# A change to a kernel

A Trainium2 kernel in Tile. Each change is traced through the code before it is run; then its result is given, and at the end why.

## The inputs

From the reference program:

~~~python
D_MODEL = 1024
BATCH = 1
SEQ = 1024
DEPTH = 2
DEC_BATCH = 8
DEC_SEQ = 8
PAST_LEN = 512
PAGE_SIZE = 128
N_META = 16
N_A_LAYERS = DEPTH // 2
N_B_LAYERS = DEPTH - N_A_LAYERS
H_A = 8
DK_A = D_MODEL // (2 * H_A)
DV_A = D_MODEL // H_A
CHUNK_A = 64
GATE_CAP = 15.0
H_B = 16
DH_B = D_MODEL // H_B
Q_BLOCK = 128
D_FF = -(-8 * D_MODEL // (3 * 256)) * 256
EPS = 1e-6
kernel_name = 'fox_mlstm_yoco_step'
_drawn_inputs = setup_inputs
def setup_inputs(seed: int = 0) -> dict:
    key = jax.random.key(seed)
    ks = jax.random.split(key, 32)
    f32 = jnp.float32
    n_pages = PAST_LEN // PAGE_SIZE
    n_phys = (DEC_BATCH * n_pages * 5) // 4
    HK, HV, HD = H_A * DK_A, H_A * DV_A, H_B * DH_B
    def nrm(k, shape, scale=1.0):
        return jax.random.normal(k, shape, f32) * scale
    def gain(k, shape):
        return 1.0 + 0.05 * jax.random.normal(k, shape, f32)
    page_table = jax.random.permutation(ks[8], n_phys)[:DEC_BATCH * n_pages].reshape(DEC_BATCH, n_pages).astype(jnp.int32)
    return {
        'x_prompt': nrm(ks[0], (BATCH, SEQ, D_MODEL)),
        'x_sample': nrm(ks[1], (DEC_BATCH, DEC_SEQ, D_MODEL)),
        'state_C': nrm(ks[2], (N_A_LAYERS, DEC_BATCH, H_A, DK_A, DV_A), 0.5),
        'state_n': nrm(ks[3], (N_A_LAYERS, DEC_BATCH, H_A, DK_A), 0.5),
        'state_m': nrm(ks[4], (N_A_LAYERS, DEC_BATCH, H_A)),
        'cache_k': nrm(ks[5], (n_phys, PAGE_SIZE, H_B, DH_B)),
        'cache_v': nrm(ks[6], (n_phys, PAGE_SIZE, H_B, DH_B)),
        'cache_logf': jax.nn.log_sigmoid(3.0 + nrm(ks[7], (n_phys, PAGE_SIZE, H_B))),
        'page_table': page_table,
        'meta_tokens': nrm(ks[9], (N_META, D_MODEL)),
        'norm_a': gain(ks[10], (N_A_LAYERS, D_MODEL)),
        'w_in_a': nrm(ks[11], (N_A_LAYERS, D_MODEL, 2 * HK + 2 * HV + 2 * H_A), D_MODEL ** -0.5),
        'b_ig_a': nrm(ks[12], (N_A_LAYERS, H_A), 0.5),
        'b_fg_a': 3.0 + nrm(ks[13], (N_A_LAYERS, H_A), 0.5),
        'mh_norm_a': gain(ks[14], (N_A_LAYERS, H_A, DV_A)),
        'w_out_a': nrm(ks[15], (N_A_LAYERS, HV, D_MODEL), HV ** -0.5),
        'norm_kv': gain(ks[16], (D_MODEL,)),
        'w_kvf': nrm(ks[17], (D_MODEL, 2 * HD + H_B), D_MODEL ** -0.5),
        'b_fg_b': 3.0 + nrm(ks[18], (H_B,), 0.5),
        'k_norm_b': gain(ks[19], (DH_B,)),
        'norm_b': gain(ks[20], (N_B_LAYERS, D_MODEL)),
        'w_qo_b': nrm(ks[21], (N_B_LAYERS, D_MODEL, HD + D_MODEL), D_MODEL ** -0.5),
        'q_norm_b': gain(ks[22], (N_B_LAYERS, DH_B)),
        'w_out_b': nrm(ks[23], (N_B_LAYERS, HD, D_MODEL), HD ** -0.5),
        'norm_ffn': gain(ks[24], (DEPTH, D_MODEL)),
        'w_gate_up': nrm(ks[25], (DEPTH, D_MODEL, 2 * D_FF), D_MODEL ** -0.5),
        'w_down': nrm(ks[26], (DEPTH, D_FF, D_MODEL), D_FF ** -0.5),
        'norm_final': gain(ks[27], (D_MODEL,)),
    }
def setup_inputs(seed=0):
    import zlib
    import numpy as np
    out = dict(_drawn_inputs(seed))
    spreads = {}
    factors = {'cache_logf': 2.945, 'norm_b': 8.0, 'q_norm_b': 8.0}
    for name, (base, spread) in spreads.items():
        noise = np.random.default_rng([zlib.crc32(name.encode()), seed]).standard_normal(out[name].shape)
        drawn = base * np.exp(spread * noise) if base else spread * noise
        out[name] = __import__('jax').numpy.asarray(drawn.astype(out[name].dtype))
    for name, factor in factors.items():
        out[name] = (out[name] * factor).astype(out[name].dtype)
    return out
~~~

## The kernel

This version passes the check below. Parts that the changes do not touch are left out, as marked.

~~~python
from contextlib import ExitStack
from itertools import chain
import concourse.bass as bass
import concourse.tile as tile
from concourse import mybir
from concourse.masks import make_identity
F32 = mybir.dt.float32
F32R = mybir.dt.float32r
I32 = mybir.dt.int32
AF = mybir.ActivationFunctionType
ALU = mybir.AluOpType
AX = mybir.AxisListType
PSUM = bass.MemoryType.PSUM
DRAM = bass.MemoryType.DRAM
P = 128
# ... lines 16 to 19 left out
NM = 16
SEQ = 1024
T0 = NS + NM
T = T0 + SEQ
NP = NM + SEQ
TT = [(0, T0)] + [(T0 + P * i, T0 + P * (i + 1)) for i in range(SEQ // P)]
NT = len(TT)
# ... lines 27 to 31 left out
HA, DK, DV = 8, 64, 128
# ... lines 33 to 50 left out
LAYERS = (Columns(NM, 0), Columns(0, NM))
# ... lines 52 to 58 left out
        self.both = [(cut(slots[2 + i]), cut(slots[6 + i])) for i in range(4)]
# ... lines 60 to 69 left out
    def sums(self, x, engine=None):
# ... lines 71 to 82 left out
class TwoNorms:
    def __init__(self, net, H, a, g, pp, Tx):
        self.net, self.y1, self.y2, self.g, self.pp, self.T = net, H[a], H[a + 1], g, pp, Tx
        self.x, self.s, self.r = net.X[a + 1], a + 1, net.nr
        self.lo, self.hi = slice(0, 4), slice(4, 8)
# ... lines 88 to 105 left out
    def second_a(self):
        lo, hi, y2 = self.lo, self.hi, self.y2
        self.net.nc.scalar.copy(self.T[1][0], self.y1[:, self.lo])
        self.sub(y2[:, lo], y2[:, hi], y2[:, lo])
    def second_b(self):
        net = self.net
        net.nc.scalar.copy(self.x[0][:, self.lo], self.y2[:, self.lo])
# ... lines 113 to 115 left out
    def second_c(self):
        for z, t in enumerate(self.t2):
            self.net.nc.scalar.copy(self.T[2][0][:, 2 * z : 2 * z + 2], t)
        self.low(self.x[1][:, self.lo], self.y2[:, self.lo], self.x[0][:, self.lo])
    def second_d(self):
        for z, t in enumerate(self.t2):
            self.low(self.T[2][1][:, 2 * z : 2 * z + 2], t, self.T[2][0][:, 2 * z : 2 * z + 2])
        self.net.nc.scalar.copy(self.x[0][:, self.hi], self.y2[:, self.hi])
    def third_a(self):
        for z, t in enumerate(self.t2):
            ks = slice(4 + 2 * z, 6 + 2 * z)
# ... lines 127 to 129 left out
    def third_c(self):
        self.net.nc.scalar.copy(self.T[4][0], self.y1[:, self.hi])
# ... lines 132 to 141 left out
class Net:
    def __init__(self, ctx, tc, I, O):
        self.ctx, self.tc, self.nc, self.I, self.O = ctx, tc, tc.nc, I, O
# ... lines 145 to 152 left out
    def mm3(self, ps, sh, sl, mh, ml, first, last):
        mm = self.nc.tensor.matmul
        mm(ps, sh, mh, start=first, stop=False)
        mm(ps, sh, ml, start=False, stop=False)
        mm(ps, sl, mh, start=False, stop=last)
    def consts(self):
        nc, I = self.nc, self.I
# ... lines 160 to 162 left out
        self.ident = c.tile([P, P], F32, name="ident")
        make_identity(nc, self.ident)
# ... lines 165 to 173 left out
        with self.pool("g0") as gp, self.pool("g0p", space=PSUM) as pp:
# ... lines 175 to 178 left out
            nc.tensor.transpose(ps, rows, self.ident[:8, :8])
            nc.vector.tensor_copy(self.gain[:, G_A : G_A + 8], ps)
    def gains(self, rows):
        nc, I = self.nc, self.I
        for at, src, n in (
            (G_F, I["norm_ffn"].rearrange("l d -> (l d)"), 16), (G_KV, I["norm_kv"], 8), (G_B, I["norm_b"][0], 8),
            (G_FIN, I["norm_final"], 8), (G_MH, I["mh_norm_a"][0].rearrange("h d -> (h d)"), 8),
        ):
# ... lines 187 to 190 left out
    def load_w(self, pieces, g=None, nk=KT, keep=None, later=None, to=None):
# ... lines 192 to 212 left out
        if g is None:
            nc.scalar.copy(hi, raw)
# ... lines 215 to 223 left out
    def split(self, src, hi, lo):
        self.nc.scalar.copy(hi, src)
# ... lines 226 to 258 left out
        at = [(w, k) for w, a, b in zip(parts, ks, ks[1:]) for k in range(b - a)]
# ... lines 260 to 268 left out
    def place(self, nm):
        self.turn[nm] += 1
        SL = self.cols.SL
        a = ("ns", "nq", "nf").index(nm) * 2 * SL + self.turn[nm] % 2 * (SL if nm != "nf" else 4)
        return self.sq[:, a : a + (SL if nm != "nf" else 4)]
    def add_sq(self, H, t, m, sp, x, late=KT - 1):
# ... lines 275 to 294 left out
    def root(self, t, pp, **kw):
# ... lines 296 to 303 left out
        f = self.place("nf")[:NR]
        nc.scalar.activation(f[:, :NC], ps[:NR, :NC], AF.Sqrt, scale=1.0 / D, bias=self.eps[:NR])
        return [ps, f]
    def diag(self, st):
# ... lines 308 to 311 left out
        nc.vector.tensor_tensor(out=d, in0=self.ident[:NR, :NR].unsqueeze(1).broadcast_to([NR, NC, NR]),
                                in1=f[:, :NC].unsqueeze(2).broadcast_to([NR, NC, NR]), op=ALU.mult)
        st.append(d)
    def spread(self, st, r):
# ... lines 316 to 318 left out
        nc.scalar.copy(r, ps[:, :SL])
# ... lines 320 to 324 left out
    def norm_jobs(self, H, t, g, r, pp=None):
# ... lines 326 to 328 left out
        def scaled(z):
            ks = slice(2 * z, 2 * z + 2)
# ... lines 331 to 338 left out
            nc.scalar.copy(xh[:, ks], y)
        def low(z):
            ks = slice(2 * z, 2 * z + 2)
            nc.vector.tensor_tensor(out=xl[:, ks], in0=ys.pop(z), in1=xh[:, ks].bitcast(F32), op=ALU.subtract)
        def product(k):
            if k < KT:
                y = ys[k] = pp.tile([P, 512], F32, name=self.uid("npy"), tag="n")[:, :SL]
                nc.vector.tensor_tensor(out=y, in0=H[t][:, k], in1=r, op=ALU.mult)
                nc.scalar.copy(xh[:, k], y)
# ... lines 348 to 361 left out
    def run(self):
        nc, tc, I, O, ctx = self.nc, self.tc, self.I, self.O, self.ctx
# ... lines 364 to 368 left out
        with ExitStack() as c1:
# ... lines 370 to 373 left out
            with ExitStack() as c2:
                vp = c2.enter_context(self.pool("vH"))
                vt = vp.tile([P, NT * HA * (DV + 1)], F32, name="vA")
                heads = self.phase_a(vt)
                SL = self.cols.SL
                H = [vt[:, KT * a : KT * b].rearrange("p (k n) -> p k n", k=KT) for a, b in self.cols.TS]
                raws = [tuple(vt[:, b : b + KT * P].rearrange("p (k n) -> p k n", k=KT) for b in (a, a + KT * P))
                        for a in (0, KT * SL)]
                self.nr = vt[:, KT * T : KT * T + SL]
                self.w2 = vt[:, :1024].rearrange("p (k n) -> p k n", k=2)
# ... lines 384 to 409 left out
    def mlp(self, H, raws, w, l, heads=None, cb=None):
# ... lines 411 to 414 left out
        self.sums = {}
        with self.pool(self.uid("nsp")) as sp, self.pool(self.uid("npp"), bufs=2, space=PSUM) as pn:
            self.ny = lambda nm: sp.tile([P, 2, SL], F32, name=nm, tag="ny", bufs=3)
# ... lines 418 to 420 left out
            self.sq = sp.tile([P, 4 * SL + 8], F32, name=f"sq{l}")
            self.turn = {"ns": 0, "nq": 0, "nf": 0}
# ... lines 423 to 428 left out
            with ExitStack() as c:
                fixed.enter_context(self.tc.manual_schedule(engines={E.PE}))
                wp = c.enter_context(self.pool(self.uid("wo")))
                pp = c.enter_context(self.pool(self.uid("po"), bufs=4, space=PSUM))
# ... lines 433 to 458 left out
                def unit(t, m, x):
                    ps = pp.tile([P, 512], F32, name=self.uid("pops"), tag="po")
# ... lines 461 to 468 left out
                    self.add_sq(H, t, m, sp, x, KT - 1 if t < 2 else KT - 3)
# ... lines 470 to 540 left out
            with cw if not cb else ExitStack(), turned:
                each = lambda t, m, x: self.add_sq(H, t, m, sp, x, KT - 4)
# ... lines 543 to 554 left out
def values_a(self, v, kp, gates, w_in, c3):
    nc, I = self.nc, self.I
# ... lines 557 to 562 left out
    with ExitStack() as cw, self.pool("ppA0", bufs=4, space=PSUM) as pp:
# ... lines 564 to 566 left out
        rr, ss = (xr.tile([P, NT], F32, name=nm, bufs=1) for nm in ("rr", "ss"))
# ... lines 568 to 618 left out
        def high(i):
            nc.scalar.copy(xh[:, :, TT[i][0] : TT[i][1]], hr[i][0][:, :, : size(i)])
        def low(i):
            at = slice(*TT[i])
# ... lines 623 to 635 left out
        def turn(i):
            n = size(i)
            for g in range(2):
                ps = xps[i, g] = tp.tile([P, 4, P], F32, name=self.uid("xps"), tag="xps")
                for k in range(4):
                    f = 4 * g + k
                    nc.tensor.transpose(ps[:, k, :n], xin[i][:n, f * P : (f + 1) * P], self.ident[:n, :n])
        def halves(i):
            n, (t0, t1) = size(i), TT[i]
            for g in range(2):
                ks = slice(4 * g, 4 * g + 4)
# ... lines 647 to 653 left out
        def squares(i):
            n = size(i)
            x = xin.pop(i)[:n]
            nc.scalar.activation(x, x, AF.Square, accum_out=ss[:n, i : i + 1])
            nc.scalar.activation(rr[:n, i : i + 1], ss[:n, i : i + 1], AF.Sqrt, scale=1.0 / D, bias=self.eps[:n])
# ... lines 659 to 674 left out
        for i in range(NT + LAG):
# ... lines 676 to 705 left out
            if i == 7:
                ps = tp.tile([P, 4, P], F32, name="gpsF", tag="xps").rearrange("p a b -> p (a b)")
                nc.tensor.transpose(ps[:, : NG - G_F], rows, self.ident[: NG - G_F, : NG - G_F])
# ... lines 709 to 738 left out
        after = None
# ... lines 740 to 771 left out
def phase_a(self, vt):
    nc, I, O = self.nc, self.I, self.O
# ... lines 774 to 777 left out
    v = lambda i: vt[:, i * HA * (DV + 1) : (i + 1) * HA * (DV + 1)].rearrange("p (h d) -> p h d", h=HA)
# ... lines 779 to 876 left out
    nc, I = self.nc, self.I
# ... lines 878 to 889 left out
def cache_prep(self, lp, cs, lt, on, pp, tag):
    nc = self.nc
    ps = pp.tile([P, 512], F32, name="csps", tag=tag)
    for n in range(NPG):
        nc.tensor.transpose(ps[:, n * P : n * P + P], lp[:, n].rearrange("p b h -> p (b h)"), self.ident)
    nc.scalar.activation(lt, ps, AF.Copy, scale=-1.0)
    nc.gpsimd.memset(on, 1.0)
    nc.vector.tensor_tensor_scan(cs, on, lt, 0.0, ALU.mult, ALU.add)
    nc.vector.tensor_copy(self.clast, cs[:, PAST - 1 : PAST])
    for q in range(NQ):
        nc.gpsimd.dma_start(self.csE.rearrange("b (h q) k -> q b h k", q=NQ)[q].rearrange("b h k -> (b h) k"), cs)
@_add(Net)
def rec_prep(self, kp, gates, rp, pp):
    nc, I, O = self.nc, self.I, self.O
    tm, den, ssq = self.fin
    if True:
# ... lines 906 to 935 left out
        nc.gpsimd.affine_select(out=cap0[:, NS:], in_=cap0[:, NS:], compare_op=ALU.is_ge, fill=NEG, base=-NS,
                                pattern=[[0, NM]], channel_multiplier=1)
# ... lines 938 to 947 left out
        if True:
# ... lines 949 to 955 left out
            for dst, src in ((li, gates[:, :, :8]), (lf, lf_)):
                yield
                for q in range(3):
# ... lines 959 to 962 left out
                    for i in range(i0, i0 + 3):
                        t0, t1 = TT[i]
                        nc.tensor.transpose(ps[:, t0 - base : t1 - base], src[: t1 - t0, i, :],
                                            self.ident[: t1 - t0, : t1 - t0])
                    nc.scalar.copy(dst[:, base:end], ps[:, : end - base])
# ... lines 968 to 973 left out
            for s in range(NB):
                c = slice(s * NQ, (s + 1) * NQ)
# ... lines 976 to 1002 left out
            for g in ((0,), (1, 2, 3, 4), (5, 6, 7, 8)):
                L = TT[g[0]][1] - TT[g[0]][0]
                ps = pp.tile([P, 4, 104], F32, name=self.uid("tps"), tag="r")
                for x, i in enumerate(g):
                    nc.tensor.transpose(ps[:L, x], stk[:, TT[i][0] : TT[i][1]], self.ident[:104, :104])
# ... lines 1008 to 1016 left out
def recurrence(self, kp, rec, v, qkD, fill, gate):
    nc, I, O = self.nc, self.I, self.O
# ... lines 1019 to 1025 left out
    C = self.C
    E = mybir.EngineType
    with ExitStack() as cr, self.pool("recAp", bufs=2, space=PSUM) as pp:
# ... lines 1029 to 1034 left out
        with self.pool("sampA") as sp:
            R = self.chunk_load(0, r0, *args)
            N = dict(eb=r0.tile([P, HA, P], F32, name="eb1", tag="eb", bufs=2))
            self.first_load(R, sp)
# ... lines 1039 to 1043 left out
            self.first_queries(R, sp)
# ... lines 1045 to 1050 left out
            self.chunk_out(0, R, r0, *args, den, ssq, f, sp)
            ahead = r0.tile([P, HA, P], F32, name="eb2", tag="eb", bufs=2)
            nc.gpsimd.dma_start(ahead, eD[:, TT[2][0] : TT[2][1]].partition_broadcast(P))
            self.first_states(R, sp, pp, v, wcS, bm, f, self.decay_steps(1, N, tm, cap), N)
# ... lines 1055 to 1110 left out
def last_state(self, C, pp, rp):
    nc, O = self.nc, self.O
    for a in range(2):
        cs = C[a * 64 : a * 64 + 64]
        nc.gpsimd.dma_start(O["p_C"][0, 0, a::2].rearrange("j k v -> k j v"), cs[:, :, :DV])
# ... lines 1116 to 1119 left out
    nc.tensor.transpose(ps[:4, :], n, self.ident)
# ... lines 1121 to 1145 left out
def first_load(self, R, sp):
    nc, I = self.nc, self.I
    W = 4 * 96 + 16
    qq = sp.tile([P, 512 + 2 * W], F32, name="qq")
    R["q2"] = qq[:, :512].rearrange("p (j z t) -> p j z t", z=2, t=NS)
    R["qms"] = [qq[:, 512 + z * W : 512 + z * W + W] for z in range(2)]
    R["y"] = [sp.tile([P, 2, DV], F32, name=f"y{g}") for g in range(4)]
    R["km"] = [sp.tile([T0, HA, 2, DK], F32, name="km0"),
               qq[:T0, : HA * P].rearrange("p (h a k) -> p h a k", h=HA, a=2)]
    R["jk"] = sp.tile([P, DV], F32, name="jk0")
    C0 = R["C0"] = sp.tile([P, 4, HA, DV + 1], F32, name="C0")
    n0 = R["n0"] = sp.tile([32, 2, DK], F32, name="n0")
# ... lines 1158 to 1163 left out
def first_sums(self, R, pp):
    nc = self.nc
    ps = pp.tile([P, 512], F32, name="n0p", tag="sps")
    nc.tensor.transpose(ps[:, :32], R["n0"].rearrange("p a k -> p (a k)"), self.ident[:32, :32])
# ... lines 1168 to 1183 left out
def chunk_scores(self, i, R, rp, pp, kp, C, v, qkD, eD, wD, tm, f):
# ... lines 1185 to 1188 left out
    for j in range(4):
        for g in range(2):
            r = slice(g * 64, g * 64 + 64)
# ... lines 1192 to 1199 left out
def chunk_keys(self, i, R, pp, tm):
# ... lines 1201 to 1204 left out
    for j in range(4):
        nc.tensor.transpose(kps[:L, j, :], qk[:, 4 + j, :L], self.ident)
# ... lines 1207 to 1211 left out
def first_queries(self, R, sp):
# ... lines 1213 to 1222 left out
def chunk_state(self, i, R, pp, kp, C, v, qkD, eD, wD, tm, wcP, f):
    nc = self.nc
    Cn, Cw = C[i % 2], C[2]
    s = slice(NS, T0) if i == 0 else slice(0, P)
    for z in range(2):
        js = slice(2 * z, 2 * z + 2)
# ... lines 1229 to 1233 left out
        if i == 0:
            nc.scalar.copy(Cn[:, js, :], ps)
# ... lines 1236 to 1241 left out
def chunk_out(self, i, R, rp, pp, kp, C, v, qkD, eD, wD, tm, den, ssq, f, sp=None, exp=None, then=None, between=None, after=None):
# ... lines 1243 to 1245 left out
    at, qw = R["eb"], R["qw"]
    W = 96
    nps = []
    def done(ps, g, hs):
        hx = slice(hs[0], hs[0] + 3, 2)
        nc.vector.tensor_copy(den[:L, i, hx], ps[:L, :, DV])
        if i == 0:
            y = R["y"][g]
            nc.scalar.copy(y[:L], ps[:L, :, :DV])
# ... lines 1255 to 1257 left out
        else:
            nc.scalar.copy(v(i)[:L, hx, :DV], ps[:L, :, :DV])
    new = lambda g: pp.tile([P, 2, DV + 1], F32, name=f"nps{i}{g}", tag="nps")
    def carried(ps, first):
        for x in range(2):
            for a in range(2):
                r, j = slice(a * 64, a * 64 + 64), x if first else 2 + x
                nc.tensor.matmul(ps[a][:L, x, :], qw[r, j, :], Cp[r, j, :], start=(first and x == 0),
                                 stop=(not first and x == 1), skip_group_check=True)
    if i == 0:
        for g, hs in enumerate(((0, 2), (4, 6), (1, 3), (5, 7))):
            f(4)
            ps = new(g)
            for x, h in enumerate(hs):
# ... lines 1272 to 1274 left out
                for a in range(2):
                    rr = slice(a * 64, a * 64 + 64)
# ... lines 1277 to 1322 left out
def first_states(self, R, sp, pp, v, wcS, bm, f, steps, N):
    nc, O = self.nc, self.O
    C0 = R["C0"]
    for j in range(4):
# ... lines 1327 to 1334 left out
        for h in range(HA):
            ps = pp.tile([P, DV + 1], F32, name=f"cs{j}{h}", tag="cps")
# ... lines 1337 to 1350 left out
    nn = sp.tile([P, 32], F32, name="nnS")
    nc.vector.tensor_copy(nn, C0[:, :, :, DV].rearrange("p j h -> p (j h)"))
    ps = pp.tile([P, P], F32, name="nnp", tag="cps")
    nc.tensor.transpose(ps[:32, :], nn, self.ident)
# ... lines 1355 to 1360 left out
def norm_heads(self, t, v, rp):
    nc = self.nc
    tm, den, ssq = self.fin
    g = slice(3 * t, 3 * t + 3)
# ... lines 1365 to 1382 left out
def gate_head(self, t, h, v, og, pp, tag):
# ... lines 1384 to 1388 left out
    for i in GRP[t]:
        t0, t1 = TT[i]
        nc.tensor.transpose(ps[:, t0 - g0 : t1 - g0], v(i)[: t1 - t0, h, :DV], self.ident[: t1 - t0, : t1 - t0])
# ... lines 1392 to 1395 left out
def ffn(self, H, l, weights, order, TA, pn, pair, each, early, end=None):
    nc, I = self.nc, self.I
# ... lines 1398 to 1406 left out
    with self.pool(f"ffn{l}") as fp, self.pool(f"ffnp{l}", space=PSUM) as pp:
# ... lines 1408 to 1416 left out
        bank = lambda nm: pp.tile([P, 512], F32, name=self.uid(nm), tag="d", bufs=6)
# ... lines 1418 to 1421 left out
        class Unit:
# ... lines 1423 to 1452 left out
            def m1_out(u, h):
                u.c[h] = place()
                nc.scalar.copy(u.c[h], u.ps[h, 1])
# ... lines 1456 to 1496 left out
        sums = [(j, c) for j in range(NC) for c in range(0, 512, P)]
# ... lines 1498 to 1522 left out
        runs = (((0, 1), range(7)),) if each else (((0, 1), range(5)), ((0,), (5, 6)), ((1,), (5, 6)))
# ... lines 1524 to 1614 left out
        with fixed(E.DVE, E.Activation):
# ... lines 1616 to 1676 left out
            tail = None if each else Tail(self, fp, bank, pn, fs0[:, 1024:])
# ... lines 1678 to 1686 left out
            def square(t, m):
# ... lines 1688 to 1690 left out
                elif t > 1:
                    tail.square(t, m)
# ... lines 1693 to 1695 left out
            for i, (hs, z, c) in enumerate(seq if each else seq[:-2]):
# ... lines 1697 to 1712 left out
                for m, h in [(m, h) for h in hs for m in range(4)] if apart else [(m, h) for m in range(4) for h in hs]:
                    ms = slice(m * P, m * P + P)
# ... lines 1715 to 1747 left out
                if not each and i == len(seq) - 4:
                    tail.gains()
                if not each and i == len(seq) - 3:
                    tail.second()
# ... lines 1752 to 1768 left out
            else:
                tail.finish(acc, [(wpart[i], hpart[i, 1]) for i in range(len(seq) - 2, len(seq))])
class Tail:
    def __init__(self, net, fp, bank, pn, place):
        self.net, self.bank, self.pn = net, bank, pn
        self.TT, self.TS = net.cols.TT, net.cols.TS
        self.at = self.TT[DONE[3][0]][0]
# ... lines 1776 to 1802 left out
    def turn(self, ps, i, k):
        self.net.nc.tensor.transpose(ps[:, k % 4 * P : k % 4 * P + P], self.net.H[:, k, slice(*self.TT[i])], self.net.ident)
# ... lines 1805 to 1845 left out
        sums = (self.sum, self.last)
# ... lines 1847 to 1850 left out
def final(self, t, fp, pools):
# ... lines 1852 to 1857 left out
    def turn(t0, t1, ps):
        for g in range(2):
            ps.append(pn.tile([P, 512], F32, name=self.uid("fin"), tag="n"))
            for k in range(4):
                nc.tensor.transpose(ps[g][: t1 - t0, k * P : k * P + P], self.H[:, 4 * g + k, t0:t1], self.ident)
    as_out = lambda g, a: a.rearrange("p (k n) -> p k n", k=out[g].shape[1])
    for i in DONE[t]:
# ... lines 1865 to 1879 left out
        for g in range(2):
            gs = slice(g * 512, g * 512 + 512)
# ... lines 1882 to 1889 left out
def first_values(self, H, pp, pn, begin):
# ... lines 1891 to 1894 left out
    for tiles in ((0, 1), (5,), (2, 3), (4,), (6, 7), (8,)):
        vs = self.ny(f"vf{tiles[0]}").rearrange("p k t -> p (k t)")[:, :512].rearrange("p (i d) -> p i d", i=2)
        for z, i in enumerate(tiles):
# ... lines 1898 to 1908 left out
            nc.scalar.copy(vs[:m, z], ps[:m, :256])
# ... lines 1910 to 1924 left out
        self.value_rows(vs[:, : len(tiles)], tiles[0], slice(0, 256))
# ... lines 1926 to 1945 left out
def value_scratch(self):
    scr = lambda n, s: self.dram.tile(s, F32, name=n)
    self.vD = scr("vD", [NP, D])
    self.vsD = scr("vsD", [NS, D])
@_add(Net)
def value_rows(self, t, i0, cs):
    O = self.O
    n = t.shape[1]
    flat = lambda a: a.rearrange("t h d -> t (h d)")
    for po, so in ((flat(O["p_v"][0]), flat(O["s_v"].rearrange("b t h d -> (b t) h d"))), (self.vD, self.vsD)):
        if i0 == 0:
            self.nc.gpsimd.dma_start(so[:, cs], t[:NS, 0, :])
            self.nc.gpsimd.dma_start(po[:NM, cs], t[NS:T0, 0, :])
        a = max(i0, 1)
        self.nc.gpsimd.dma_start(po[NM + (a - 1) * P : NM + (i0 + n - 1) * P, cs].rearrange("(i p) d -> p i d", p=P),
                                 t[:, a - i0 :, :])
@_add(Net)
def phase_b(self, ys, w7, cb):
    nc, I, O = self.nc, self.I, self.O
# ... lines 1965 to 1973 left out
    with self.pool("fb", bufs=2) as fp, self.pool("fbp", bufs=2, space=PSUM) as pp:
# ... lines 1975 to 1984 left out
        def out_rows(t, po, so, cs):
            nc.gpsimd.dma_start(so[:, cs], t[:NS, 0, :])
            nc.gpsimd.dma_start(po[:NM, cs], t[NS:T0, 0, :])
            nc.gpsimd.dma_start(po[NM:, cs].rearrange("(i p) d -> p i d", p=P), t[:, 1:, :])
        flat = lambda a: a.rearrange("t h d -> t (h d)")
        for c in (3, 1, 2):
            vs = fp.tile([P, NT, 256], F32, name=f"vst{c}", tag="vst")
            def evac(i, m, ps):
                nc.scalar.copy(vs[:m, i, :], ps[:m, :256])
                if c == 3:
                    nc.scalar.copy(lf[:m, i, :], ps[:m, 256:272])
            self.tm_proj([wkv[:, D + 256 * c : D + 256 * c + (272 if c == 3 else 256)]], G_KV, pp, "b", 4, evac,
                         parts=self.v3 if c == 3 else ())
            cs = slice(256 * c, 256 * c + 256)
            self.value_rows(vs, 0, cs)
# ... lines 2000 to 2009 left out
        for w, g, gi, dst, dstS in ((wkv, G_KV, 0, self.kD, self.kS), (wqo, G_B, 1, self.qD, self.qS)):
            gcol = gc[:, gi : gi + 1]
            for c in range(4):
                raw = fp.tile([P, NT, 256], F32, name=self.uid("raw"), tag="raw")
                nc.gpsimd.memset(raw[NS:, 0, :], 0.0)
                ss = fp.tile([P, NT, 4], F32, name=self.uid("ss"), tag="ss")
                nc.gpsimd.memset(ss, 1.0)
                def evac(i, m, ps):
                    nc.scalar.copy(raw[:m, i, :], ps[:m, :256])
                    sq = fp.tile([P, 256], F32, name=self.uid("sqb"), tag="sqb")
                    nc.scalar.activation(sq[:m], ps[:m, :256], AF.Square)
                    nc.vector.tensor_reduce(out=ss[:m, i, :], in_=sq[:m].rearrange("p (h d) -> p h d", d=DH),
                                            op=ALU.add, axis=AX.X)
                def turn(q, v4, c=c, raw=raw, gi=gi, gcol=gcol, dst=dst, dstS=dstS):
                    for hp in range(2):
# ... lines 2025 to 2028 left out
                        for i in GRP[q]:
                            t0, t1 = TT[i]
                            nc.tensor.transpose(ps[:, t0 - g0 : t1 - g0], raw[: t1 - t0, i, hp * P : hp * P + P],
                                                self.ident[: t1 - t0, : t1 - t0])
# ... lines 2033 to 2049 left out
                    if gi == 0 and q == 2:
                        out_rows(raw, flat(O["p_k"][0]), flat(O["s_k"].rearrange("b t h d -> (b t) h d")),
                                 slice(256 * c, 256 * c + 256))
                def then(q, raw=raw, ss=ss, turn=turn):
                    qs = slice(3 * q, 3 * q + 3)
                    nc.scalar.activation(ss[:, qs], ss[:, qs], AF.Sqrt, scale=1.0 / DH, bias=self.eps)
                    nc.vector.reciprocal(ss[:, qs], ss[:, qs])
                    v4 = raw[:, qs, :].rearrange("p i (h d) -> p (i h) d", d=DH)
                    nc.vector.tensor_tensor(out=v4, in0=v4, in1=ss[:, qs, :].rearrange(
# ... lines 2059 to 2072 left out
    with self.pool("spp") as sp, self.pool("sp2", bufs=2) as s2, self.pool("gb", bufs=3) as fp, \
# ... lines 2074 to 2092 left out
        with self.tc.manual_schedule(engines={mybir.EngineType.PE}):
            self.attend_sample(sk, sp, s2, pp, cq, ncn, masks, ys, gates())
# ... lines 2095 to 2098 left out
def forget(self, lf):
    nc, I, O = self.nc, self.I, self.O
    with self.pool("fg") as fp, self.pool("fgp", bufs=1, space=PSUM) as pp:
# ... lines 2102 to 2107 left out
        nc.gpsimd.dma_start(O["p_logf"][0, :NM], lf[NS:T0, 0, :])
        nc.gpsimd.dma_start(O["p_logf"][0, NM:].rearrange("(i p) h -> p i h", p=P), lf[:, 1:, :])
        yield
        lt = fp.tile([HB, T], F32, name="ltB")
        for q in range(3):
            ps = pp.tile([HB, 512], F32, name=f"fgps{q}", tag="fg")
            g0, g1 = TG[q]
            for i in GRP[q]:
                t0, t1 = TT[i]
                nc.tensor.transpose(ps[:, t0 - g0 : t1 - g0], lf[: t1 - t0, i, :], self.ident[: t1 - t0, : t1 - t0])
            nc.scalar.activation(lt[:, g0:g1], ps[:, : g1 - g0], AF.Copy, scale=-1.0)
        on = fp.tile([HB, NP], F32, name="onB")
# ... lines 2120 to 2125 left out
        for i in range(8):
            nc.tensor.transpose(ps[:, i, :], cn[:, NM + i * P : NM + (i + 1) * P], self.ident[:HB, :HB])
# ... lines 2128 to 2141 left out
def sample_prep(self, sp):
    nc, I, O = self.nc, self.I, self.O
    ln = sp.tile([P, NQ], F32, name="csn")
# ... lines 2145 to 2147 left out
    on = sp.tile([P, NQ], F32, name="cson")
    nc.gpsimd.memset(on, 1.0)
    cn = sp.tile([P, NQ], F32, name="cscn")
# ... lines 2151 to 2156 left out
    cq = sp.tile([P, NB], F32, name="cqS")
    ncn = sp.tile([P, NB, NS], F32, name="ncn")
    cnew = sp.tile([P, NB, NQ], F32, name="cnew")
# ... lines 2160 to 2177 left out
def sample_masks(self, sp):
    nc = self.nc
    dm = sp.tile([P, 4, DH], F32, name="dm")
# ... lines 2181 to 2188 left out
    for z in range(2):
        q = sp.tile([P, 8, 32], F32, name=f"qb{z}")
# ... lines 2191 to 2208 left out
def attend_sample(self, sk, sp, s2, pp, cq, ncn, masks, Y, fill):
    nc, I, O = self.nc, self.I, self.O
# ... lines 2211 to 2213 left out
    vn = sp.tile([NS, D], F32, name="vnS")
# ... lines 2215 to 2219 left out
    def load(b):
# ... lines 2221 to 2231 left out
        for z in range(2):
            r = slice(z * 64, z * 64 + 64)
# ... lines 2234 to 2237 left out
    def turn(b, n):
        R = rows[b]
        kT = R["kT", n] = early.pop(0) if early else s2.tile([P, 8, PAGE], F32, name=f"kT{b}{n}", tag="kT")
        for g in range(2):
            pk = pp.tile([P, 4, P], F32, name=f"ktp{b}{n}{g}", tag="kt")
            for j in range(4):
                nc.tensor.transpose(pk[:, j, :], R["kp"][n][:, (4 * g + j) * P : (4 * g + j + 1) * P], self.ident)
            (nc.scalar.copy if g else nc.vector.tensor_copy)(kT[:, 4 * g : 4 * g + 4, :], pk)
# ... lines 2246 to 2267 left out
    def turn_p(b):
        R = rows[b]
        s, pn = R["s"], R["pn"]
        pt = R["pt"] = s2.tile([P, 5, P], F32, name=f"ptS{b}", tag="ptS", bufs=1)
        ps = pp.tile([P, 4, P], F32, name=f"ptp{b}", tag="kt")
        for n in range(NPG):
            nc.tensor.transpose(ps[:, n, :], s[:, n * P : n * P + P], self.ident)
        nc.scalar.copy(pt[:, :4, :], ps)
        nc.tensor.transpose(pn[:NS, 64 : 64 + P], s[:, PAST:], self.ident)
        nc.vector.tensor_copy(pt[:NS, 4, :], pn[:NS, 64 : 64 + P])
    def product(b):
        R = rows[b]
        pt = R["pt"]
        po = R["po"] = pp.tile([P, 512], F32, name=f"po{b}", tag="po", bufs=1)
        for n in range(NPG + 1):
            for c in range(4):
                src, m = (R["vp"][n], P) if n < NPG else (vn, NS)
                nc.tensor.matmul(po[32 * c : 32 * c + 32, :256], pt[:m, n, 32 * c : 32 * c + 32],
                                 src[:, 256 * c : 256 * c + 256], start=(n == 0), stop=(n == NPG))
        od = s2.tile([P, 4, DH], F32, name=f"od{b}", tag="od", bufs=1)
        nc.vector.scalar_tensor_tensor(out=od, in0=po[:, :256].rearrange("p (x d) -> p x d", x=4), scalar=R["r"],
# ... lines 2289 to 2291 left out
    def out(b):
        po = rows[b]["po"]
        bs = slice(b * NQ, (b + 1) * NQ)
        nc.tensor.transpose(po[:DH, 256 : 256 + P], rows[b]["o1"], self.ident)
        ov = po[:DH, 256 : 256 + P].rearrange("d (j z q) -> d j z q", z=2, q=NQ)
# ... lines 2297 to 2314 left out
        if x == NB:
            f(4)
            turn_p(b)
            f(3)
            product(b)
            f(3)
            out(b)
            break
        load(x)
        f(2)
        turn(x, 0)
        f(2)
        turn(x, 1)
        f(2)
        turn_p(b)
        f(3)
        score(x, 0)
        product(b)
        score(x, 1)
        f(2)
        turn(x, 2)
        f(2)
        out(b)
        turn(x, 3)
        f(3)
        score(x, 2)
        score(x, 3)
        new_keys(x)
    for _ in fill:
        pass
KSPLIT = {1: (144,), 2: (272,), 3: (400,), 4: (272, 256), 5: (400, 256), 6: (400, 384), 7: (512, 400),
          8: (384, 384, 272)}
QG = (0, 3, 1, 2)
LEAD = 9
@_add(Net)
def attend_prompt(self, ys):
    nc, tc = self.nc, self.tc
    with self.pool("ap", bufs=1) as sp, self.pool("ap2", bufs=2) as s2, self.pool("app", bufs=2, space=PSUM) as pp:
        mask = sp.tile([P, P], F32, name="mneg")
        nc.gpsimd.memset(mask, 0.0)
        nc.gpsimd.affine_select(out=mask, in_=mask, compare_op=ALU.is_ge, fill=NEG, base=0, pattern=[[-1, P]],
                                channel_multiplier=1)
        tails = [sp.tile([P, P], F32, name=f"tail{x}") for x in range(2)]
        for x in tails:
            nc.gpsimd.memset(x, 0.0)
        w7f = [w.bitcast(F32).rearrange("p k n -> p (k n)") for w in self.w7]
        def last_gate():
            for t, (t0, t1) in enumerate(TG):
                n = t1 - t0
                ps = pp.tile([P, 1024], F32, name=f"og7{t}", tag="tp")
                xh, xl = self.XG[t]
                for k in range(KT):
                    self.mm3(ps[:, :n], *(w[:, k, :] for w in self.w7), xh[:, k, :], xl[:, k, :], k == 0, k == KT - 1)
                    yield
                s = (firstt.pop() if firstt else s2.tile([P, 2, 2, 256], F32, name=f"og7s{t}", tag="th", bufs=3)).rearrange(
                    "p a b q -> p (a b q)")
                nc.scalar.activation(s[:, :n], ps[:, :n], AF.Sigmoid)
                nc.gpsimd.dma_start(self.og2D[7, :, t0:t1], s[:, :n])
        def first_tile():
            og0 = w7f[1][:, : KT * NS].rearrange("p (k n) -> p k n", k=KT)
            nc.sync.dma_start(og0, self.og2D[:, :, :NS].rearrange("m p t -> p m t"))
            yield
            nc.vector.tensor_tensor(out=ys, in0=ys, in1=og0, op=ALU.mult)
            self.split(ys, *(x[:, :, NM:T0] for x in self.xs))
            yield
        heads = {}
        def place_k(hp, nm=None):
            if nm is None:
                return [place_k(hp, nm) for nm in ("qh", "kh", "kl", "ql")]
            return s2.tile([P, NP], F32R, name=f"{nm}_{hp}", tag=f"{nm}{hp % 2}", bufs=1)
        def place_c(hp):
            return s2.tile([P, 2, NP], F32, name=f"ncb_{hp}", tag=f"ncb{hp % 2}", bufs=1)
        def load_k(hp, e):
            kq = first.pop(hp, None) or place_k(hp)
            ncb = firstc.pop(hp) if hp in firstc else place_c(hp)
            for t, d in zip(kq, (self.qD[0], self.kD[0], self.kD[1], self.qD[1])):
                e.dma_start(t.bitcast(F32), d[hp])
            e.dma_start(ncb, self.cD[2 * hp : 2 * hp + 2].partition_broadcast(P))
            heads[hp] = (kq, ncb)
        def load_v(hp, e):
# ... lines 2395 to 2402 stand in the diff
                e.dma_start(og[g], self.og2D[hp, :, T0 + 256 * g : T0 + 256 * g + 256])
            vals[hp] = (vr, og)
        vals = {}
        more = {7: 72, 8: 200, 4: 88}
        row = lambda hp, qb, z: s2.tile([P, NM + P * qb + more.get(qb, 0)], F32, name=f"s{hp}_{qb}_{z}",
                                        tag=f"s{qb}")[:, : NM + P * qb]
        first, firstc, firsts = {}, {}, {}
        nd = s2.tile([P, 2, P], F32, name="nd0", tag="nd", bufs=4)
        firstv = [s2.tile([P, 9, P], F32, name="vr0", tag="vr")]
        firsto = [s2.tile([P, 256], F32, name="og0_0", tag="ogP", bufs=8)]
        first[1], firstc[1] = place_k(1), place_c(1)
        for qb in (6, 5, 7):
            firsts.update({(qb, z): row(0, qb, z) for z in range(2)})
        for qb in (3,):
            firsts.update({(qb, z): row(0, qb, z) for z in range(2)})
        smalls = {"sm": [P, 2, 2], "mx": [P, 2, 4], "nb": [P, 2], "r": [P, 2, 2]}
        firstm = {t: s2.tile(sh, F32, name=f"{t}f", tag=t, bufs=4) for t, sh in smalls.items()}
        firstm["rx"] = s2.tile([P, 2, 2, DH], F32, name="rxf", tag="rx")
        firstt = [s2.tile([P, 2, 2, 256], F32, name="th0", tag="th", bufs=3)]
        first[0] = [place_k(0, "qh")]
        for qb in (1, 2, 8):
            firsts.update({(qb, z): row(0, qb, z) for z in range(2)})
# ... lines 2425 to 2430 stand in the diff
            if x < len(blocks):
                hp, qb = blocks[x]
                d = diag[x] = s2.tile([P, 2, P], F32, name=f"nd{hp}_{qb}", tag="nd", bufs=4) if x else nd
                nk = NM + P * qb
                nc.gpsimd.tensor_tensor(out=d, in0=heads[hp][1][:, :, nk - P : nk],
                                        in1=mask.unsqueeze(1).broadcast_to([P, 2, P]), op=ALU.add)
        rows = {}
        def scores(hp, g):
            (qh, kh, kl, ql), ncb = heads[hp]
            sm = firstm.pop("sm", None)
            if sm is None:
                sm = s2.tile([P, 2, 2], F32, name=f"sm{hp}_{g}", tag="sm", bufs=4)
            ss = {}
            rows[hp, g] = (ss, sm)
            for u in range(2):
                qb = 2 * g + u + 1
                nk = NM + P * qb
                x = blocks.index((hp, qb))
                masked(x + 3)
                qs = slice(NM + P * (qb - 1), NM + P * qb)
                for z in range(2):
                    ss[z, u] = firsts.pop((qb, z)) if (qb, z) in firsts else row(hp, qb, z)
                mx = firstm.pop("mx", None)
                if mx is None:
                    mx = s2.tile([P, 2, 4], F32, name=f"mx{hp}_{qb}", tag="mx", bufs=4)
                at = c = 0
                for n in KSPLIT[qb]:
                    ps = [pp.tile([P, 512], F32, name=f"sp{hp}_{qb}_{c}_{z}", tag="sp", bufs=3) for z in range(2)]
                    for y, (a, b) in enumerate(((qh, kh), (qh, kl), (ql, kh))):
                        for z in range(2):
                            r = slice(z * 64, z * 64 + 64)
                            nc.tensor.matmul(ps[z][:, :n], a[r, qs], b[r, at : at + n], start=(y == 0), stop=(y == 2))
                    parts = [(0, n)] if at + n < nk else [(0, n - P), (n - P, n)]
                    for z in range(2):
                        for y, (o, e) in enumerate(parts):
                            nc.vector.tensor_tensor_reduce(
                                out=ss[z, u][:, at + o : at + e], in0=ps[z][:, o:e],
                                in1=diag[x][:, z] if y else ncb[:, z, at + o : at + e], scale=1.0,
                                scalar=mx[:, z, c + y - 1 : c + y] if c + y else NEG, op0=ALU.add, op1=ALU.max,
                                accum_out=mx[:, z, c + y : c + y + 1])
                    at += n
                    c += len(parts)
                    if at == nk:
                        nb = firstm.pop("nb", None)
                        if nb is None:
                            nb = s2.tile([P, 2], F32, name=f"nb{hp}_{qb}", tag="nb", bufs=4)
                        cq = self.cqP[:, qb - 1, 2 * hp : 2 * hp + 2]
                        nc.gpsimd.tensor_tensor(out=nb, in0=cq, in1=mx[:, :, c - 1], op=ALU.subtract)
                        nc.gpsimd.tensor_tensor(out=nb, in0=nb, in1=cq, op=ALU.subtract)
                        todo_exp.append((hp, g, ss, u, nb, sm))
                    yield
        def exps(n):
            for _ in range(n):
                _, _, ss, u, nb, sm = todo_exp.pop(0)
                for z in range(2):
                    nc.scalar.activation(ss[z, u], ss[z, u], AF.Exp, bias=nb[:, z : z + 1],
                                         accum_out=sm[:, u, z : z + 1])
        def units(hp, g):
            vr, og = vals[hp]
            ss, sm = rows[hp, g]
            tw = tails[QG.index(g) & 1]
            po = pp.tile([P, 512], F32, name=f"op{hp}_{g}", tag="op", bufs=1)
            nf = 2 * g + 1
            out = []
            for j0 in range(0, nf, 2):
                tail = j0 + 1 == nf
                hold = {}
                def turn(j0=j0, tail=tail, hold=hold):
                    pt = pp.tile([P, 2, 8, 64], F32, name=f"tp{hp}_{g}_{j0}", tag="tp")
                    th = s2.tile([P, 2, 2, 256], F32, name=f"th{hp}_{g}_{j0}", tag="th", bufs=3)
                    hold["th"] = th
                    hold["pt"] = pt
# ... lines 2503 to 2522 stand in the diff
                        rx = hold["rx"] = firstm.pop("rx") if "rx" in firstm else s2.tile(
                            [P, 2, 2, DH], F32, name=f"rx{hp}_{g}", tag="rx")
                        nc.gpsimd.tensor_copy(rx, hold["r"].unsqueeze(3).broadcast_to([P, 2, 2, DH]))
                def prod(j0=j0, tail=tail, hold=hold):
                    th = hold["th"]
                    mm = nc.tensor.matmul
                    if tail:
                        hold["rs"] = [hold["pt"][:, 0, 6:], po[:, 256:384].rearrange("p (u q) -> p u q", u=2)]
                        for u in range(2):
                            for h, x in enumerate(hold["rs"]):
                                r = slice(h * 64, h * 64 + 64)
                                mm(x[:, u], hold["rx"][r, u].rearrange("p z d -> p (z d)"), self.ident[r, r],
                                   start=(h == 0 or j0 == 0), stop=True, is_transpose=True, skip_group_check=True)
                    ds = [slice(z * 64, z * 64 + 64) for z in range(2)]
                    for x in range(1 if tail else 2):
                        for z in range(2):
                            mm(po[ds[z], :256], vr[:, j0 + x, ds[z]], th[:, x, z], start=(j0 + x == 0), stop=False)
                    if not tail:
                        return
                    for z in range(2):
                        mm(po[ds[z], P:256], vr[:, nf, ds[z]], th[:, 1, 0, z * P : z * P + P], start=False, stop=False)
# ... lines 2544 to 2550 stand in the diff
                    for h, x in enumerate(hold["rs"]):
                        yh = y.rearrange("p (u h q) -> p h u q", u=2, h=2)[:, h]
                        nc.vector.tensor_tensor(out=yh, in0=x, in1=yh, op=ALU.mult)
                    c0 = T0 + 256 * g
                    xh, xl = (x[:, hp, c0 : c0 + 256] for x in self.xs)
                    nc.gpsimd.tensor_copy(xh, y)
                    nc.gpsimd.tensor_tensor(out=xl, in0=y, in1=xh.bitcast(F32), op=ALU.subtract)
                out.append((turn, prod))
            return out
        groups = [(hp, g) for hp in range(8) for g in QG]
        nu = sum(g + 1 for _, g in groups)
        ns = sum(len(KSPLIT[2 * g + 1]) + len(KSPLIT[2 * g + 2]) for _, g in groups)
        def pieces():
            for hp, g in groups:
                if g == QG[1] and hp < 7:
                    load_k(hp + 1, nc.sync)
                yield from scores(hp, g)
        E = mybir.EngineType
        with tc.manual_schedule(engines={E.PE, E.DVE, E.Activation, E.Pool}):
            tile0 = first_tile()
            load_k(0, nc.sync)
            load_v(0, nc.sync)
            for x in range(3):
                masked(x)
            todo, gate = pieces(), last_gate()
            made = 0
            def ahead(slot):
                nonlocal made
                while made < ns and made < LEAD + slot * ns / (2 * nu):
                    next(todo, None)
                    made += 1
                    if slot == 0:
                        for _ in range(3):
                            next(gate, None)
                        exps(len(todo_exp) - 1)
            late = None
            slot = 0
            todo_exp = []
            for hp, g in groups:
                us = None
                for k in range(g + 1):
                    n = len(todo_exp)
                    ahead(slot)
                    if slot == 0:
                        for _ in gate:
                            pass
                    if us is None:
                        us = units(hp, g)
                        m = sum(x[:2] == (hp, g) for x in todo_exp)
                        if m:
                            m = max(y for y, x in enumerate(todo_exp) if x[:2] == (hp, g)) + 1
                        exps(m)
                        n = max(n - m, 0)
                    us[k][0]()
                    exps(n)
                    ahead(slot + 1)
                    if late:
                        late()
                    late = us[k][1]
                    slot += 2
                    if g == QG[1] and k == 2 and hp < 7:
                        load_v(hp + 1, nc.sync)
                if (hp, g) in groups[4:6]:
                    next(tile0)
            late()
_INS = ["x_prompt", "x_sample", "state_C", "state_n", "state_m", "cache_k", "cache_v", "cache_logf", "page_table",
        "meta_tokens", "norm_a", "w_in_a", "b_ig_a", "b_fg_a", "mh_norm_a", "w_out_a", "norm_kv", "w_kvf", "b_fg_b",
        "k_norm_b", "norm_b", "w_qo_b", "q_norm_b", "w_out_b", "norm_ffn", "w_gate_up", "w_down", "norm_final"]
_OUTS = [("y_prompt", (1, 1024, 1024)), ("y_sample", (8, 8, 1024)), ("p_C", (1, 1, 8, 64, 128)),
         ("p_n", (1, 1, 8, 64)), ("p_m", (1, 1, 8)), ("p_k", (1, 1040, 16, 64)), ("p_v", (1, 1040, 16, 64)),
         ("p_logf", (1, 1040, 16)), ("s_C", (1, 8, 8, 64, 128)), ("s_n", (1, 8, 8, 64)), ("s_m", (1, 8, 8)),
         ("s_k", (8, 8, 16, 64)), ("s_v", (8, 8, 16, 64)), ("s_logf", (8, 8, 16))]
def body(tc, I, O):
    with ExitStack() as ctx:
        Net(ctx, tc, I, O).run()
def kernel(**inputs):
    import numpy as _np
    import concourse.bacc as _bacc
    from concourse import mybir as _mybir
    from concourse.bass_utils import run_bass_kernel_spmd as _run
    nc = _bacc.Bacc("TRN2", target_bir_lowering=False, num_devices=1, dynamic_dma_scratch_size=4096)
    arrays, I, O = {}, {}, {}
# ... lines 2633 to 2635 left out
        I[name] = nc.dram_tensor(f"in_{name}", a.shape, _mybir.dt.from_np(a.dtype), kind="ExternalInput").ap()
# ... lines 2637 to 2642 left out
~~~

## The check

Each version is built for the chip and then run in the instruction-level simulator with its race detector on. The run must end, and the outputs must be finite and agree with the reference within bounds. A version can fail by a data race, a semaphore race, a deadlock, NaN or inf, wrong values, a read of memory that it has not written, or a refusal by the build. The simulator fills memory that was never written with NaN and refuses most reads of bytes that still belong to an earlier tile. Tile gives a tile its slot at its first write; tiles of one tag take their slots in the order in which the code first writes them, while other ready work may be reordered; a deadlock over slots is found when the kernel is built. The race detector takes semaphore waits and drains, with what follows from them, as order. Queue order serves between TensorE's matmuls and transposes, except in the row-tile case below; on another engine it does not order a compute instruction's write after an earlier compute instruction's read, whatever the distance. It also counts as data races, when nothing orders them, two engines on one PSUM bank and 32-partition quadrant, reads included; two matmuls from different row tiles of one tiling mode into one bank and quadrant; and two Pool instructions in which different Q7 cores both read or both write the same 16 partitions, the cores being counted from each operand's start partition. A wait on an engine's compute instruction covers its earlier compute instructions. Most reads of SBUF or PSUM bytes last written under another tensor's name are refused, padding included.

## Change 1, to the kernel above

~~~diff
--- before.py
+++ after.py
@@ -2395,8 +2395,7 @@
             cs = slice(hp * P, hp * P + P)
             vr = firstv.pop() if hp == 0 else s2.tile([P, 9, P], F32, name=f"vr{hp}", tag="vr")
             e.dma_start(vr[:, :8, :], self.vD[: 8 * P, cs].rearrange("(j p) d -> p j d", p=P))
-            nc.gpsimd.memset(vr[:, 8, :], 0.0)
-            e.dma_start(vr[:NM, 8, :], self.vD[8 * P :, cs])
+            e.dma_start(vts[hp % 2][LAST], self.vD[NM:, cs].rearrange("(j p) d -> p j d", p=P)[LAST])
             og = {}
             for g in QG:
                 og[g] = firsto.pop() if firsto else s2.tile([P, 256], F32, name=f"og{hp}_{g}", tag="ogP", bufs=8)
@@ -2425,6 +2424,10 @@
         first[0] += [place_k(0, nm) for nm in ("kh", "kl", "ql")]
         firsts.update({(4, z): row(0, 4, z) for z in range(2)})
         firstc[0] = place_c(0)
+        LAST = slice(P - NM, P)
+        vts = [sp.tile([P, 8, P], F32, name=f"vt{x}") for x in range(2)]
+        for x in vts:
+            nc.gpsimd.memset(x, 0.0)
         blocks = [(hp, 2 * g + u + 1) for hp in range(8) for g in QG for u in range(2)]
         diag = {}
         def masked(x):
@@ -2503,20 +2506,19 @@
                     ts = [(z, u, j0 + x) for x in range(1 if tail else 2) for z in range(2) for u in range(2)]
                     if tail:
                         ts += [(z, 1, nf) for z in range(2)]
+                    if tail:
+                        flat = pt[:, 1].rearrange("p a q -> p (a q)")
+                        for z, u in ((1, 1), (1, 0), (0, 1), (0, 0)):
+                            e, o = (nf + u) * P + NM, 352 + (2 * z + u) * 32
+                            nc.tensor.transpose(flat[:, o : o + 64], ss[z, u][64:, e - P : e], self.ident[64:, 64:])
                     for y, (z, u, j) in enumerate(ts):
                         for h in range(2):
                             r = slice(h * 64, h * 64 + 64)
                             nc.tensor.transpose(pt[:, h, y], ss[z, u][r, j * P : j * P + P], self.ident[r, r])
-                    if tail:
-                        for z in range(2):
-                            for u in range(2):
-                                nc.tensor.matmul(pt[:NM, 1, 6 + z, u * 32 : u * 32 + 32],
-                                                 ss[z, u][64:, (nf + u) * P : (nf + u) * P + NM],
-                                                 self.ident[64:, 96:], start=True, stop=True)
                     n = len(ts)
                     nc.scalar.copy(th.rearrange("p x z (u h q) -> p h (x z u) q", h=2, q=64)[:, :, :n], pt[:, :, :n])
                     if tail:
-                        nc.scalar.copy(tw[:NM], pt[:NM, 1, 6:].rearrange("p a q -> p (a q)"))
+                        nc.scalar.copy(tw[96:], pt[96:, 1, 6:].rearrange("p a q -> p (a q)"))
                         hold["r"] = firstm.pop("r") if "r" in firstm else s2.tile([P, 2, 2], F32, name=f"r{hp}_{g}",
                                                                                   tag="r", bufs=4)
                         nc.vector.reciprocal(hold["r"], sm)
@@ -2544,7 +2546,7 @@
                     for u in range(2):
                         for z in range(2):
                             c = (2 * z + u) * 32
-                            mm(po[ds[z], u * P + 96 : u * P + P], vr[:, nf + u, ds[z]], tw[:, c : c + 32],
+                            mm(po[ds[z], u * P + 96 : u * P + P], vts[hp % 2][:, nf + u - 1, ds[z]], tw[:, c : c + 32],
                                start=False, stop=(u == 1))
                     y = og[g]
                     nc.vector.tensor_tensor(out=y, in0=po[:, :256], in1=y, op=ALU.mult)
~~~

### Trace

1. The hunks, in order.
- Hunk 1 (`load_v`): drops the Pool memset and the DMA of `vr[:, 8, :]`. Adds a DMA into `vts[hp % 2][LAST]`, partitions 112:128, shape [16, 8, 128], from `vD[NM:, cs]`.
- Hunk 2: defines `LAST = slice(112, 128)` and two SBUF tiles `vt0`, `vt1` of [128, 8, 128] fp32 in pool `sp` (bufs 1), each zeroed on Pool.
- Hunk 3 (`turn`): replaces four matmuls into `pt[:16, 1, 6+z, ...]` by four transposes into `flat[:, o:o+64]`, issued before the main loop. The `tw` copy moves to partitions 96:128.
- Hunk 4 (`prod`): the stationary operand of the tail matmuls becomes `vts[hp % 2][:, nf+u-1, ds[z]]`.

2. What the old tail computed. The moving operand `self.ident[64:, 96:]` selects queries 96..127. The output `pt[k, 1, 6+z, u*32+n]` held `ss[z,u][96+n, (nf+u)*128+k]` for k in 0..15. `tw[k, (2z+u)*32+n]` met `vr[k, nf+u]`, key row (nf+u)*128+k. Partitions 16:128 of `tw` were zero from the `tails` memset.

3. New transposes, shapes and ranges. With qb = 2g+u+1 = nf+u, the row width is 16+128*qb, so `e` equals that width and `e-P:e` is the last 128 keys, in bounds. For g=0, u=0: keys 16:144. For g=3, u=1: keys 912:1040.
The input is [64, 128], the identity `ident[64:, 64:]` is [64, 64], the output [128, 64]. Both SBUF operands start at partition 64 and the output starts at partition 0, an agreeing tile position. The output is fp32 in PSUM, 256 bytes wide.
`pt` is 2*8*64*4 = 4096 bytes, two banks, and `pt[:, 1]` is the second, 512 columns. The offsets are (1,1): 448:512, (1,0): 416:480, (0,1): 384:448, (0,0): 352:416. The highest column is 511, inside the bank.

4. Do the overlapping writes leave the wanted columns? Column o+n holds query 64+n, so queries 96..127 sit at o+32:o+64, which is 384+(2z+u)*32.
- (1,1) leaves the wanted part at 480:512 and surplus at 448:480.
- (1,0) overwrites 448:480 with its wanted part, surplus at 416:448.
- (0,1) overwrites 416:448, surplus at 384:416.
- (0,0) overwrites 384:416, surplus at 352:384.
Columns 352:384 lie in slot y=5 (320:384). In the tail `ts` has 4+2 = 6 entries, so the main loop writes `pt[:, 1, 5]` afterwards and covers the surplus. The Trainium skill, "PSUM — Partial Sum Buffer", states that matmuls start and complete in program order. All writes into this bank read from partitions 64:128, one row tile, so queue order holds. The final layout is column (2z+u)*32 within `pt[:, 1, 6:]`, equal to `c` in `prod`.

5. Overwrite or accumulate? Each overlapped region was just written, so its bits are set after an fp32 transpose. A transpose lacking the first flag would add. The printed calls show each transpose as a single operation: rotating `tp` slots are written by transposes with no zeroing, and `prod` must use `mm(..., start=(h == 0 or j0 == 0), is_transpose=True)` to obtain a transpose without the flag. A flagged transpose clears bits only, leaves data, and overwrites. Nothing accumulates in this bank afterwards: `rs[0]` is `pt[:, 0, 6:]`, the other bank, and `rs[1]` is in `po`.

6. The copy into `tw`. `pt[96:, 1, 6:]` is columns 384:512 on partitions 96:128, all written in step 4 under this `pt`. Partition p holds key e-128+p. Partitions 112:128 hold keys e-16:e = (nf+u)*128 .. +16, the same keys as in step 2. Input and output both start at partition 96, a quadrant start, 32 partitions, on ScalarE, which may read PSUM. Partitions 0:96 of `tw` keep the memset zeros.
Partitions 96:112 hold keys e-32:e-16, already counted in the block nf+u-1 products. Do they count twice? They meet `vts[..][96:112]`, zero from `nc.gpsimd.memset(x, 0.0)`; the DMA writes only 112:128. The values are exponentials of masked scores, finite, so the product is zero.

7. The value rows. `vD` has 1040 rows, so `vD[16:]` has 1024, j = 8. Element [p, j] is row 16+128j+p. For p = 112+k this is 128(j+1)+k. With j = nf+u-1 the row is 128(nf+u)+k, as in step 2. The index j runs from 0 (g=0, u=0) to 7 (g=3, u=1), row 1039 at most. The DMA has equal dtypes, 512-byte runs, 16*8 = 128 descriptors, on the sync queue. `value_rows` writes all 1040 rows for each column block it is given; the lines for block 0 are partly left out, and the old loads read the same rows.

8. Removed writes to `vr[:, 8]`. Is slot 8 still read? The reads are `vr[:, j0+x]`, at most 6, and `vr[:, nf]`, at most 7. Slot 8 is unwritten and unread. The tile's first write in code order is still the DMA of `[:, :8]`; the tag order vr0, vr1, ... is unchanged. Release of a slot still waits on all readers of its tile.

9. Name binding. `LAST` and `vts` are assigned before the first call `load_v(0, nc.sync)`, so the closures resolve.

10. Reuse of `vts`. `load_v(hp+1)` is traced at g=3, k=2 of head pair hp and writes `vts[(hp+1)%2]`, last read by pair hp-1. That pair's final `prod` (g=2) is held in `late` and runs at the first slot of pair hp (g=0, k=0), before the load in trace order. For hp=0: `vt1` is loaded after its memset. For hp=1: `vt0` is reloaded for pair 2 after pair 0's last `prod`. For hp=6: `vt1` is loaded for pair 7. Readers of pair hp+1 are traced after its load. Tile therefore draws the write-after-read and read-after-write waits on one named tile.

11. Deadlock? The new DMA stands where the removed one stood on the sync queue and waits on matmuls of pair hp-1, the same point at which the `vr` slot (bufs 2) is freed. The memsets are traced before the manual schedule and depend only on slots. No cycle appears in the printed lines.

12. PSUM neighbours. ScalarE reads `pt` twice after the TensorE writes, on tracked dependencies. `prod` writes bank 0 of `pt` as before. The `tw` alternation over `QG.index(g) & 1` is untouched.

13. Space. The growth is 2*8*128*4 = 8192 bytes per partition, with `vr` unchanged at 9 slots. The total cannot be formed, since the pools live around `attend_prompt` are left out. The hand-ordered `first*` tiles point to a closely packed layout, so a refusal for space is possible but not shown.

14. Weighing. Indices, values and ordering agree with the old code in steps 3 to 12. The riskiest new access is the chain of overlapping transposes, closed by the order `((1, 1), (1, 0), (0, 1), (0, 0))` and by the later write of `pt[:, 1, 5]`. The double count is closed by the `vts` memset. The open risk is the 8 KiB of SBUF. The forecast is a pass.

Verdict before the run: it passes the check (chance of passing: 70 in 100).

### Result

The version passed the check.

## Why change 1 passed

A near version failed with a data race:

~~~text
PsumBankConflict: PSUM bank conflict (core 0): PE WRITE(tp0_0_0_20813) and the earlier PE WRITE(tp0_0_0_20813) both use PSUM bank 5, partitions 0-31, and nothing orders them: the earlier instruction is PE instruction #13130 and engine PE is only synchronized with PE instructions through #13103. PSUM collision: two Tensor Engine matmuls from different row tiles (stationary operands at SBUF partitions 0 and 64, tiling mode 64x128) write the same PSUM bank quadrant (partitions 0-127 and 0-127) without ordering. The PE array runs different row tiles of one tiling mode concurrently; on trn2 this is NRT error 1004 (PSUM_COLLISION) at 4 or more fp32 columns per matmul and silently wrong sums at 1-2 [cut]
~~~

From that version to this one:

~~~diff
--- before.py
+++ after.py
@@ -2507,17 +2507,17 @@
                     if tail:
                         ts += [(z, 1, nf) for z in range(2)]
+                    if tail:
+                        flat = pt[:, 1].rearrange("p a q -> p (a q)")
+                        for z, u in ((1, 1), (1, 0), (0, 1), (0, 0)):
+                            e, o = (nf + u) * P + NM, 352 + (2 * z + u) * 32
+                            nc.tensor.transpose(flat[:, o : o + 64], ss[z, u][64:, e - P : e], self.ident[64:, 64:])
                     for y, (z, u, j) in enumerate(ts):
                         for h in range(2):
                             r = slice(h * 64, h * 64 + 64)
                             nc.tensor.transpose(pt[:, h, y], ss[z, u][r, j * P : j * P + P], self.ident[r, r])
-                    if tail:
-                        for z in range(2):
-                            for u in range(2):
-                                e = (nf + u) * P + NM
-                                nc.tensor.transpose(pt[:, z, 6 + u], ss[z, u][64:, e - P : e], self.ident[64:, 64:])
                     n = len(ts)
                     nc.scalar.copy(th.rearrange("p x z (u h q) -> p h (x z u) q", h=2, q=64)[:, :, :n], pt[:, :, :n])
                     if tail:
-                        nc.scalar.copy(tw[96:].rearrange("p (z u q) -> p z u q", z=2, u=2), pt[96:, :, 6:, 32:])
+                        nc.scalar.copy(tw[96:], pt[96:, 1, 6:].rearrange("p a q -> p (a q)"))
                         hold["r"] = firstm.pop("r") if "r" in firstm else s2.tile([P, 2, 2], F32, name=f"r{hp}_{g}",
                                                                                   tag="r", bufs=4)
~~~

The exposed place is the four added transposes, whose operands `ss[z, u][64:, e - P : e]` and `self.ident[64:, 64:]` start at partition 64. The rule comes from the Trainium skill, "PSUM — Partial Sum Buffer": different row tiles must not write one bank and quadrant together, and the hardware raises a collision error. The message states the same.

In the main loop `pt[:, h, y]` gives each row tile its own bank: h=0 writes the first, h=1 the second. The near version wrote `pt[:, z, 6 + u]`, so for z=0 a partition-64 transpose landed in the first bank. The message reports operands at partitions 0 and 64 meeting in bank 5 of `tp0_0_0_20813`, the earlier being #13130, with PE synchronized only through #13103. In that tile only the first bank takes writes from both row tiles, and its only partition-64 writers are the added z=0 transposes; the message does not name which partition-0 write they met.

`flat = pt[:, 1]` keeps all four in the partition-64 bank. Only columns 384:512 are free there, so the 64-column outputs overlap. The descending order leaves queries 96..127 at 384+(2z+u)*32, and the later write of `pt[:, 1, 5]` covers the surplus at 352:384. The old matmuls also wrote `pt[:NM, 1, 6 + z, ...]`, the same bank. `vts` partitions 96:112 stay zero, so no key counts twice. A chip run: not run.

The trace in hindsight. Step 4 decided it: it found every write into the second bank coming from partitions 64:128, one row tile, and traced the overlap order. Step 5 inferred the transposes' overwrite from how `prod` passes `start`; the builder's flag is not printed, and the agreeing outputs settle it in the simulator. Step 7 rested on left-out lines for column block 0 of `vD`, and step 13 on left-out pools. The pass settles both, and the 8192 added bytes per partition fit. Step 12 did not test the `hold["rs"]` write into `pt[:, 0, 6:]` for its row tile; it reads partitions 0:64, matching that bank.

To carry over. When a TensorE write is added to a PSUM tile whose banks are divided between row tiles, check that the start partition of its operands matches that of every other unsynchronized TensorE write of the same tiling mode into the same bank and quadrant. Where such outputs overlap, list by column which write lands last.
